# A change to a kernel

A Trainium2 kernel in Tile for eight cores. Each change is traced through the code before it is run; then its result is given, and at the end why.

## The inputs

From the reference program:

~~~python
D_MODEL = 1024
BATCH = 1
SEQ = 256
DEPTH = 1
CHUNK = 64
MEM_LEN = 256
CONV_DIM = D_MODEL
CONV_WIDTH = 3
SB_HEADS = 16
SB_HEAD_DIM = 64
SB_DIM = SB_HEADS * SB_HEAD_DIM
SB_BLOCK = 128
X_HEADS = 4
X_HEAD_DIM = 256
X_DIM = X_HEADS * X_HEAD_DIM
N_BRANCH = 3
D_FF = 4 * D_MODEL
EPS = 1e-6
IN_SPLITS = [CONV_DIM, CONV_DIM, CONV_DIM, SB_DIM, SB_DIM, SB_DIM, X_DIM, N_BRANCH * D_MODEL]
IN_COLS = int(sum(IN_SPLITS))
DEPTH_2 = 2
FOX_HEADS = 8
FOX_HEAD_DIM = 64
FOX_WIDTH = FOX_HEADS * FOX_HEAD_DIM
RET_HEADS = 4
RET_HEAD_DIM = 128
RET_WIDTH = RET_HEADS * RET_HEAD_DIM
MIX_WIDTH = FOX_WIDTH + RET_WIDTH
IN_COLS_2 = 3 * FOX_WIDTH + FOX_HEADS + 4 * RET_WIDTH
D_FF_2 = 4 * D_MODEL
Q_BLOCK = 128
RET_CHUNK = 128
ROPE_BASE = 10000.0
LN_EPS = 1e-5
GN_EPS = 1e-5
DEEPNORM_ALPHA = (2 * DEPTH_2) ** 0.25
DEEPNORM_BETA = (8 * DEPTH_2) ** -0.25
_drawn_inputs = setup_float32
def setup_float32(seed=0):
    out = dict(first_inputs(seed))
    for name, value in second_inputs(seed + 1).items():
        if name != "x":
            out[name + "_2"] = value
    return out
def setup_float32(seed=0):
    import zlib
    import numpy as np
    out = dict(_drawn_inputs(seed))
    spreads = {}
    factors = {'g_mix': 2.689,
     'g_mem': 8.0,
     'q_norm_g': 8.0,
     'k_norm_g': 8.0,
     'g_mlp': 3.034,
     'ret_gn_g_2': 8.0}
    for name, (base, spread) in spreads.items():
        noise = np.random.default_rng([zlib.crc32(name.encode()), seed]).standard_normal(out[name].shape)
        drawn = base * np.exp(spread * noise) if base else spread * noise
        out[name] = __import__('jax').numpy.asarray(drawn.astype(out[name].dtype))
    for name, factor in factors.items():
        out[name] = (out[name] * factor).astype(out[name].dtype)
    return out
def setup_inputs():
    return {k: jnp.asarray(v).astype(jnp.bfloat16) for k, v in setup_float32(0).items()}
~~~

## The kernel

This version passes the check below. Parts that the changes do not touch are left out, as marked.

~~~python
import numpy as np
from concourse import mybir
import concourse.bass as bass
A8 = ("core_a", "core_b", "hbm")
BF = mybir.dt.bfloat16
HF = mybir.dt.float16
F32 = mybir.dt.float32
ACT = mybir.ActivationFunctionType
OP = mybir.AluOpType
AX = mybir.AxisListType
ALPHA = (2 * 2) ** 0.25
def input_shard_spec():
    col = (None, None, A8)
    return {
        "w_conv_out": col, "w_sb_out": col, "w_x_out": col, "w_out": col,
        "w_up": col, "w_down": (None, A8, None),
        "w_out_2": col, "w_ff1_2": col, "w_ff2_2": (None, A8, None),
        "conv_w": col, "g_mlp": (None, A8), "b_forget_2": (None, A8),
        "ret_gn_g_2": (None, ("core_a", "core_b"), "hbm"),
    }
def _consts():
    i = np.arange(128)
    s, t = i[:, None], i[None, :]
    ident = (s == t).astype(np.float32)
    mask01 = (s < t).astype(np.float32)
    tri = -(s >= t).astype(np.float32)
    nones = -np.ones((128, 128), np.float32)
    perm = np.zeros((128, 128), np.float32)
    for m in range(64):
        perm[m + 64, m] = -1.0
        perm[m, m + 64] = 1.0
    half = 64
    inv = 10000.0 ** (-np.arange(half, dtype=np.float32) / half)
    ang = np.arange(256, dtype=np.float32)[:, None] * inv[None, :]
    cos = np.concatenate([np.cos(ang).T, np.cos(ang).T], 0)
    sin = np.concatenate([np.sin(ang).T, np.sin(ang).T], 0)
    ch = np.concatenate([ident, -nones, mask01, tri, nones, perm], 1)
    cr = np.concatenate([cos, sin], 1)
    foxneg = np.where(t > s, -1e30, 0.0)
    sbneg = np.where(s >= t, -1e30, 0.0)
    cbb = np.concatenate([ident, foxneg, sbneg], 1)
    cf = np.concatenate([(s <= t).astype(np.float32), np.ones((128, 128))], 1).astype(np.float32)
    dec = np.zeros((4, 128, 384), np.float32)
    for h in range(4):
        lg = np.log(1.0 - 2.0 ** (-5.0 - h))
        d0 = (t - s).astype(np.float64)
        d1 = d0 + 128
        b0 = np.where(d0 >= 0, np.exp(lg * np.maximum(d0, 0)), 0.0)
        b1 = np.exp(lg * d1)
        dec[h] = np.concatenate([b0, b1, b0], 1) * (128 ** -0.5)
    return ch, cr, cbb, cf, dec
def kernel(tc, ins, outs):
    import ml_dtypes
    nc = tc.nc
    out = outs[0]
    G = [list(range(8))]
    ch_np, cr_np, cbb_np, cf_np, dec_np = _consts()
    ch_d = nc.inline_tensor(ch_np.astype(np.float16), name="chf")
    cr_d = nc.inline_tensor(cr_np.astype(np.float16), name="crf")
    cbb_d = nc.inline_tensor(cbb_np.astype(ml_dtypes.bfloat16), name="cbf")
# ... lines 61 to 64 left out
    with es:
# ... lines 66 to 71 left out
        pm = es.enter_context(tc.tile_pool(name="pm", bufs=4, space=bass.MemoryType.PSUM))
        pa = es.enter_context(tc.tile_pool(name="pa", bufs=4, space=bass.MemoryType.PSUM))
        def W(name, shape, dt=BF, tag=None):
            return wp.tile(shape, dt, name=name, tag=tag or name)
        def T(name, shape, dt=F32, bufs=None, tag=None):
            if tag is None:
                if dt == F32 and list(shape) == [128, 256]:
                    tag, bufs = "f256", 8
                elif dt == F32 and shape[-1] in (384, 512) or list(shape) == [128, 2, 256] and dt == F32:
                    tag, bufs = "f512", 4
                elif shape[-1] <= 2:
                    bufs = bufs or 2
                else:
                    bufs = min(bufs or 2, 2)
            return tp.tile(shape, dt, name=name, tag=tag or name, **({"bufs": bufs} if bufs else {}))
        cnt = [0]
        def PM(shape, dt=F32):
            cnt[0] += 1
            return pm.tile(shape, dt, name="pm%d" % cnt[0], tag="mm")
        def PA(shape, dt=F32):
            cnt[0] += 1
            return pa.tile(shape, dt, name="pa%d" % cnt[0], tag="acc")
        def R(name, shape, dt=HF, tag=None):
            return ap_.tile(shape, dt, name=name, tag=tag or name)
        V, S, P, gp, sy = nc.vector, nc.scalar, nc.tensor, nc.gpsimd, nc.sync
        Uag = [R("uag%d" % i, [128, 8, 256]) for i in range(3)]
        Mag = R("mag", [128, 8, 256])
        X1ag = R("x1ag", [128, 8, 256])
        Sag = [R("sag%d" % i, [9, 512], F32) for i in range(3)]
        Sag = Sag + Sag[1:]
        PAg = R("pag", [128, 8, 256], BF)
        X2ag = [Uag[2], Uag[0]]
# ... lines 104 to 106 left out
        odd = pid % 2
        vec1 = W("vec1", [64, 128])
        vec2 = W("vec2", [32, 128])
        V.memset(vec1[:], 0.0)
        V.memset(vec2[:], 0.0)
        xt = T("xt", [128, 2, 1024], BF, bufs=4, tag="b4")
        xv = ins["x"][0].rearrange("(a p) n -> p a n", p=128)
        cbb = W("cbb", [128, 384])
        S.dma_start(out=xt[:, 0, :], in_=xv[:, 0, :])
        gp.dma_start(out=vec1[0:8, :], in_=ins["g_mix"][0].rearrange("(k p) -> k p", p=128))
        S.dma_start(out=cbb[:, 0:128], in_=cbb_d[:, 0:128])
        S.dma_start(out=xt[:, 1, :], in_=xv[:, 1, :])
        S.dma_start(out=cbb[:, 128:384], in_=cbb_d[:, 128:384])
        cb = W("cb", [128, 768], HF)
        gp.dma_start(out=cb[:], in_=ch_d[:, :])
        ident_b, foxneg, sbneg = cbb[:, 0:128], cbb[:, 128:256], cbb[:, 256:384]
        ident, ones_h, mask01, tri, nones, perm = [cb[:, i * 128:(i + 1) * 128] for i in range(6)]
        rows = {"g_mix": (0, 0)}
        nr = [8, 0]
        def vrow(name, ap, n, grp, w=128, eng=gp):
            vec = (vec1, vec2)[grp]
            eng.dma_start(out=vec[nr[grp]:nr[grp] + n, 0:w], in_=ap)
            rows[name] = (grp, nr[grp])
            nr[grp] += n
        vrow("g_mem", ins["g_mem"][0].rearrange("(k p) -> k p", p=128), 8, 0)
        vrow("qn", ins["q_norm_g"][0].rearrange("(k p) -> k p", p=128), 2, 0)
        vrow("kn", ins["k_norm_g"][0].rearrange("(k p) -> k p", p=128), 2, 0)
        vrow("conv_w", ins["conv_w"][0], 3, 0)
        vrow("g_mlp", ins["g_mlp"][:, :], 1, 0)
        w_in = ins["w_in"][0]
        def wsl(name, src, c0, n, eng=sy):
            t = W(name, [128, 8, n], tag={"w_sq": "s2a", "w_sk": "s2b", "w_sv": "s3", "w_ch": "s2c"}.get(name))
            eng.dma_start(out=t[:], in_=src[:, bass.ds(c0, n)].rearrange("(k p) n -> p k n", p=128))
            return t
# ... lines 141 to 145 left out
        sy.dma_start(out=mt[:], in_=mv_)
# ... lines 147 to 154 left out
        sy.dma_start(out=xl[:], in_=ins["x"][0][:, bass.ds(pid * 128, 128)].rearrange("(a p) n -> p a n", p=128))
        def wout(name, src, tag=None):
            t = W(name, [128, 8, 128], tag=tag)
            sy.dma_start(out=t[:], in_=src.rearrange("(p j) n -> p j n", p=128))
            return t
        def gate(t):
            gp.memset(t[0:1, 0, 0:1], 0.0)
        def wup(name, src, tag):
            t = W(name, [128, 8, 512], tag=tag)
            gate(t)
            for h in range(2):
                sy.dma_start(out=t[:, :, h * 256:(h + 1) * 256], in_=src[:, h * 256:(h + 1) * 256].rearrange("(p j) n -> p j n", p=128))
            return t
        def wdown(name, src, tag):
            t = W(name, [128, 4, 1024], tag=tag)
            gate(t)
            for h in range(2):
                sy.dma_start(out=t[:, :, h * 512:(h + 1) * 512], in_=src[:, h * 512:(h + 1) * 512].rearrange("(k p) n -> p k n", p=128))
            return t
        w_yo = {}
        for i in (1, 2, 0):
            w_yo[i] = wout("w_yo%d" % i, ins[("w_conv_out", "w_sb_out", "w_x_out")[i]][0])
        w_o = wout("w_o", ins["w_out"][0])
        for nm in ("ln1_g_2", "ln1_b_2", "ln2_g_2", "ln2_b_2"):
            vrow(nm, ins[nm][:, bass.ds(pid * 128, 128)], 2, 1, eng=sy)
        gbr = W("gbr", [1, 256])
        sy.dma_start(out=gbr[:, 0:128], in_=ins["ln2_g_2"][1:2, bass.ds(pid * 128, 128)])
        sy.dma_start(out=gbr[:, 128:256], in_=ins["ln2_b_2"][1:2, bass.ds(pid * 128, 128)])
# ... lines 183 to 194 left out
        d2 = [{}, {}]
        def pj(t, l, c0, n):
            sy.dma_start(out=t, in_=ins["w_in_2"][l][:, bass.ds(c0, n)].rearrange("(p j) n -> p j n", p=128))
        def load_ret(l):
            d = d2[l]
            d["rk"] = W("rk%d" % l, [128, 8, 128], tag="s2c" if l else "w_cc")
            gate(d["rk"])
            pj(d["rk"][:], l, 2056 + hd * 128, 128)
            d["rq"] = W("rq%d" % l, [128, 8, 128], tag="s2b" if l else "w_cb")
            gate(d["rq"])
            pj(d["rq"][:], l, 1544 + hd * 128, 128)
        def load_tok(l):
            d = d2[l]
            t = d["tok"] = W("tok%d" % l, [128, 8, 257], tag="s3" if l else "w_k")
            gate(t)
            pj(t[:, :, 0:64], l, 1024 + pid * 64, 64)
            pj(t[:, :, 64:128], l, 2568 + hd * 128 + (1 - odd) * 64, 64)
            pj(t[:, :, 128:192], l, 2568 + hd * 128 + odd * 64, 64)
            pj(t[:, :, 192:256], l, 3080 + pid * 64, 64)
            pj(t[:, :, 256:257], l, 1536 + pid, 1)
        def load_fqk(l):
            d = d2[l]
            d["fqk"] = W("fqk%d" % l, [128, 8, 128], tag="s2a" if l else "w_g0")
            gate(d["fqk"])
            pj(d["fqk"][:, :, 0:64], l, pid * 64, 64)
            pj(d["fqk"][:, :, 64:128], l, 512 + pid * 64, 64)
        def load_mlp(l):
            d = d2[l]
            t = d["o"] = W("wo2_%d" % l, [128, 8, 128], tag="w_g2" if l else "w_g1")
            gate(t)
            sy.dma_start(out=t[:], in_=ins["w_out_2"][l].rearrange("(p j) n -> p j n", p=128))
            d["f1"] = wup("wf1_%d" % l, ins["w_ff1_2"][l], "wup_a" if l else "wup_b")
            d["f2"] = wdown("wf2_%d" % l, ins["w_ff2_2"][l], "wdn_a" if l else "wdn_b")
        onesb = W("onesb", [128, 1])
        V.memset(onesb[:], 1.0)
        ones9 = W("ones9", [9, 128], F32)
        V.memset(ones9[:], 1.0)
        eps5 = W("eps5", [128, 1], F32)
        V.memset(eps5[:], 1e-5)
        zero = W("zero", [128, 1], F32)
        V.memset(zero[:], 0.0)
        one = W("one", [128, 1], F32)
        V.memset(one[:], 1.0)
        mhalf = W("mhalf", [128, 2], F32)
        V.memset(mhalf[:], -0.5)
        one11 = W("one11", [1, 128])
        V.memset(one11[:], 1.0)
# ... lines 242 to 248 left out
        fkA = W("fkA", [97, 256], HF)
        def act(o, i, f, bias=None, scale=1.0, **kw):
            S.activation(o, i, f, bias=bias if bias is not None else zero[0:i.shape[0], :], scale=scale, **kw)
        def copyS(o, i, scale=1.0):
            S.activation(o, i, ACT.Copy, scale=scale)
        def mm(o, l, r, start, stop):
            P.matmul(o, l, r, start=start, stop=stop, skip_group_check=True)
        def preload():
            w_ = T("pre", [128, 1], F32, bufs=1)
            act(w_[:], one[:], ACT.Exp)
        vt1 = W("vt1", [128, 64], F32)
        vt2 = W("vt2", [128, 32], F32)
        def vcol(name, k=0):
            g, c = rows[name]
            return (vt1, vt2)[g][:, c + k:c + k + 1]
        for i, e in enumerate((1e-6, 1e-5, 1e-5)):
            gp.memset(Sag[i][:, 0:256], 0.0)
            gp.memset(Sag[i][:, 256:512], e)
        gp.memset(z2[:], 0.0)
        gp.memset(zt[:], 0.0)
        gp.memset(fqA[:], 0.0)
        gp.memset(fqA[64:65, :], 16.0)
        gp.memset(fqA[96:97, :], 16.0)
        cc = es.enter_context(tc.collective(
            replica_groups=G, shared_outs=[t[:] for t in Uag + [Mag, X1ag, PAg]] + [t[0:8, :] for t in Sag[:3]], sems=30))
        semi = [0]
        def bcast(sends, acq, after=None):
            s = cc.sems[semi[0]]
            semi[0] += 1
            tot = 0
            for o, i, pat in sends:
                tot += cc.remote_dma_broadcast_einops(o, i, remote_sem=s, **pat)
            if after:
                after()
            cc.wait_inc(s, tot, acquire=[a for a in acq])
        AGP = dict(repeat="R (a b) f -> S (R a) b f", sizes={"b": 8})
        def ag(dst, src, after=None):
            bcast([(dst, src, AGP)], [dst], after)
        def keep_warm(t, n):
            ps = PM([128, 256])
            for _ in range(n):
                mm(ps[:], ident, t, True, True)
        def diag_bc(col2):
            ps = PM([128, 256])
            for a in range(2):
                dg = T("dg", [128, 128], HF, bufs=4, tag="dg")
                V.tensor_scalar(dg[:], ident, col2[:, a:a + 1], None, OP.mult)
                mm(ps[:, a * 128:(a + 1) * 128], ones_h, dg[:], True, True)
            return ps
        def proj(w, x, n0=0, n=128, po=0, ps=None, stop=True):
            ps = PM([128, 256]) if ps is None else ps
            for k in range(8):
                mm(ps[po:po + n, 0:256] if len(ps.shape) == 2 else ps, w[:, k, n0:n0 + n], x[:, k, :], k == 0, stop and k == 7)
            return ps
        def transpose_in(tok, gname, name, engs):
            xg = T(name, [128, 8, 256], HF, bufs=4, tag="b4")
            for kk in range(2):
# ... lines 306 to 339 left out
        def sb_z(ps, hp, first, last):
            mm(ps[:, 0:256], kT[hp, 0:128], qT[hp, :], first, last)
            mm(ps[:, 256:384], kT[hp, 128:256], qT[hp, 128:256], False, last)
# ... lines 343 to 439 left out
        rq = T("rqx", [128, 2], F32, bufs=1)
# ... lines 441 to 443 left out
        ch = T("ch", [128, 256], F32, bufs=1)
# ... lines 445 to 459 left out
        pbs, nbs, sms = [], [], []
# ... lines 461 to 500 left out
        ag(Uag[2][:], oX[:])
        uC = R("uC", [128, 256])
        V.tensor_tensor(uC[:], cb_ps[:], y[:], OP.mult)
        hold = {}
        def up1():
            hold["w_up"] = wup("w_up", ins["w_up"][0], "wup_a")
        ag(Uag[0][:], uC[:], up1)
        gt = R("gt", [128, 3, 256], F32)
        for i in range(3):
# ... lines 510 to 532 left out
        def gate3(t):
            gp.memset(t[0:1, 0:1], 0.0)
# ... lines 535 to 546 left out
        def dn1():
            hold["w_dn"] = wdown("w_dn", ins["w_down"][0], "wdn_a")
# ... lines 549 to 551 left out
        def stats_send(xgs, xf, ln, dst, after=None):
            xs = T("xs", [128, 2, 256], BF, bufs=2)
            act(xs[:, 1, :], xf, ACT.Square)
            if ln:
                V.tensor_copy(xs[:, 0, :], xf)
            else:
                gp.memset(xs[:, 0, :], 0.0)
            st_ps = PM([1, 512])
            mm(st_ps[:], mean1[:], xs[:].rearrange("p a f -> p (a f)"), True, True)
            st = T("st", [1, 512], F32, bufs=1)
            copyS(st[:], st_ps[:])
            sg = Sag[sidx[0]]
            sidx[0] += 1
            sends = [(sg[0:8, :], st[:], dict(repeat="R p f -> S (R p) f"))]
            if dst is not None:
                sends = [(dst[:], xgs, AGP)] + sends
            bcast(sends, ([dst[:]] if dst is not None else []) + [sg[0:8, :]], after)
            return sg
        def ln_a(sg, mean=True):
            m_ps = PM([128, 2, 2])
            for q in range(0 if mean else 1, 2):
                for a in range(2):
                    P.matmul(m_ps[:, q, a:a + 1], sg[:, q * 256 + a * 128:q * 256 + (a + 1) * 128], ones9[:, 0:1], start=True, stop=True)
            if not mean:
                r1 = T("r1", [128, 2], F32, bufs=1)
                V.reciprocal(r1[:], m_ps[:, 1, :])
                return r1
            nmu = T("tnm", [128, 2], F32)
            V.tensor_scalar(nmu[:], m_ps[:, 0, :], -1.0, None, OP.mult)
            v = T("tvar", [128, 2], F32)
            V.tensor_tensor(v[:], nmu[:], nmu[:], OP.mult)
            V.scalar_tensor_tensor(v[:], m_ps[:, 1, :], 1.0, v[:], OP.mult, OP.subtract)
            rs = T("trs", [128, 2], F32)
            gp.tensor_tensor(rs[:], v[:], mhalf[:], OP.pow)
            return nmu, v, rs
        def ln_b(st):
            nmu, v, rs = st
            V.tensor_copy(zt[:, :, 0], nmu[:])
            V.tensor_tensor(zt[:, :, 32], v[:], rs[:], OP.mult)
            z_ps = PM([33, 256], HF)
            for a in range(2):
                P.transpose(z_ps[:, a * 128:(a + 1) * 128], zt[:, a, :], ident)
            ms = T("ms", [33, 256], HF, bufs=2)
            V.tensor_copy(ms[:], z_ps[:])
            return ms
        def ln_c(st, sg):
            r_ps = diag_bc(st[2])
            rstd = T("rstd", [128, 256], F32)
            copyS(rstd[:], r_ps[:])
            u_ps = PM([128, 256])
            P.matmul(u_ps[:], ones9[:], sg[:, 0:256], start=True, stop=True)
            mu = T("mu", [128, 256], F32)
            copyS(mu[:], u_ps[:])
            return mu, rstd
        def colsum(z, w, n, name):
            ps = PM([33, n])
            for j in range(8):
                mm(ps[:], z[:, j, :], w[:, j, 0:n], j == 0, j == 7)
            t = T(name, [33, n], HF, bufs=1)
            V.tensor_copy(t[:], ps[:])
            return t
        def mlp(xag, w1, w2_, cs, sg, wait_fn, after=None):
            hid = T("hid", [128, 4, 256], BF, bufs=1)
            ups = [PM([128, 2, 256]) for _ in range(2)]
            st = ms = None
            def up(m):
                for j in range(8):
                    mm(ups[m // 2][:, m % 2, :], w1[:, j, m * 128:(m + 1) * 128], xag[:, j, :], j == 0 and m % 2 == 0, j == 7 and cs is None)
            def evac(i):
                rl = T("rl", [128, 2, 256], F32)
                act(rl[:], ups[i][:], ACT.Relu)
                V.tensor_tensor(hid[:, 2 * i:2 * i + 2, :], rl[:], rl[:], OP.mult)
            def corr(m):
                mm(ups[m // 2][:, m % 2, :], cs[:, m * 128:(m + 1) * 128], ms[:], False, True)
            up(0)
            if cs is not None:
                st = ln_a(sg)
            up(1)
            if cs is None:
                evac(0)
                st = ln_a(sg, False)
            up(2)
            if cs is not None:
                ms = ln_b(st)
            up(3)
            if cs is not None:
                for m in range(4):
                    corr(m)
                    if m == 1:
                        evac(0)
            evac(1)
            part = T("part", [128, 8, 256], BF, bufs=4, tag="b4")
            accs = [PA([128, 2, 256]) for _ in range(4)]
            for n in range(8):
                for k in range(2):
                    mm(accs[n % 4][:, n // 4, :], w2_[:, k, n * 128:(n + 1) * 128], hid[:, k, :], k == 0 and n < 4, False)
            for n in range(8):
                for k in range(2, 4):
                    mm(accs[n % 4][:, n // 4, :], w2_[:, k, n * 128:(n + 1) * 128], hid[:, k, :], False, k == 3)
                if n % 2:
                    V.tensor_copy(part[:, n, :], accs[n % 4][:, n // 4, :])
                else:
                    copyS(part[:, n, :], accs[n % 4][:, n // 4, :])
            bcast([(PAg[:], part[:], dict(rearrange="R p S f -> S p R f"))], [PAg[:]], after)
            wait_fn(st)
            ps = PM([128, 256])
            for r in range(8):
                mm(ps[:], ident_b, PAg[:, r, :], r == 0, r == 7)
            return ps
        ps = PM([128, 256])
        for j in range(8):
            mm(ps[:], w_o[:, j, :], Mag[:, j, :], j == 0, j == 7)
        xgs = T("xgs", [128, 256], HF)
        V.scalar_tensor_tensor(xgs[:], ps[:], gh[:], x0g[:], OP.mult, OP.add)
        x1 = R("x1", [128, 256], F32)
        V.scalar_tensor_tensor(x1[:], ps[:], 0.5, x0[:], OP.mult, OP.add)
        def l0a():
            load_ret(0)
            load_tok(0)
        sg = stats_send(xgs[:], x1[:], False, X1ag, l0a)
        keep_warm(xgs[:], 8)
        bfb = W("bfb", [128, 2], F32)
        gnt = W("gnt", [128, 2], F32)
        gbt = [W("gb1_0", [128, 8, 33]), W("gb1_1", [128, 8, 33]), W("gb2_0", [128, 8, 33])]
        GB = {}
        def setup_late():
# ... lines 678 to 697 left out
            V.tensor_scalar(gnt[:], gn_ps[:], 0.5, None, OP.mult)
        def ga_col(nm, l):
            i = ("ln1_g_2", "ln1_b_2", "ln2_g_2", "ln2_b_2").index(nm)
            return GB["a"][:, 2 * i + l:2 * i + l + 1]
        r2m = R("r2m", [128, 256], F32)
        def wait0(r1):
            r_ps = diag_bc(r1)
            copyS(r2m[:], r_ps[:])
            setup_late()
            keep_warm(hold["x"], 6)
        late = {}
        def l0b():
            load_fqk(0)
            late["c"] = late_consts()
        hold["x"] = xgs[:]
        ps = mlp(X1ag, hold["w_up"], hold["w_dn"], None, sg, wait0, l0b)
        crt, cf, dec = late["c"]
        cosT, sinT = crt[:, 0:256], crt[:, 256:512]
        triu, ones_f = cf[:, 0:128], cf[:, 128:256]
        t = T("t", [128, 256], F32)
        V.tensor_tensor(t[:], ps[:], r2m[:], OP.mult)
        x2b = R("x2b", [128, 256])
        V.tensor_tensor(x2b[:], t[:], x1[:], OP.add)
        x2 = R("x2", [128, 256], F32)
        V.tensor_tensor(x2[:], t[:], x1[:], OP.add)
        ag(X2ag[0][:], x2b[:], lambda: load_mlp(0))
        keep_warm(x2b[:], 10)
        aY = R("aY", [128, 256], F32)
        aYg = R("aYg", [128, 256], F32)
        xin = X2ag[0]
        sgn = None
        css = None
        for l in range(2):
# ... lines 731 to 737 left out
                if norm and a == 0:
                    lst = ln_a(sgn)
            rtk = lst[2] if norm else None
            kq_ps = PM([128, 2, 256])
            for i, nm in ((1, "rk"), (0, "rq")):
                for j in range(8):
                    mm(kq_ps[:, i, :], d[nm][:, j, :], xin[:, j, :], j == 0 and i == 1, j == 7 and not norm)
# ... lines 745 to 751 left out
            for a in range(2):
                V.scalar_tensor_tensor(fl[:, a:a + 1], tk_ps[a][:, 256:257], rtk[:, a:a + 1] if norm else 1.0, bfb[:, l:l + 1], OP.mult, OP.add)
            fa = T("fa", [128, 2], F32)
            act(fa[:], fl[:], ACT.Abs)
            act(fa[:], fa[:], ACT.Exp, scale=-1.0)
            qk = T("rqk", [128, 2, 256], HF, bufs=1)
            copyS(qk[:], kq_ps[:])
            act(fa[:], fa[:], ACT.Ln, bias=one[:])
            preload()
            fqk_ps = PM([128, 256])
            for j in range(8):
# ... lines 763 to 809 left out
            mm(ro_ps[:, 1, :], inn[:, 256:384], tv[:, 1, 64:192], False, True)
            copyS(fkA[64:97, :], z_ps[64:97, :])
            if norm:
                mu, rstd = ln_c(lst, sgn)
                V.scalar_tensor_tensor(fqA[0:64, :], fqk_ps[0:64, :], 0.125, rstd[0:64, :], OP.mult, OP.mult)
                V.tensor_tensor(fkA[0:64, :], fqk_ps[64:128, :], rstd[64:128, :], OP.mult)
            else:
# ... lines 817 to 822 left out
                mm(s_ps[:, 0:n], fqA[:, a * 128:(a + 1) * 128], fkA[:, 0:n], True, False)
                mm(s_ps[:, a * 128:n], ident_b, foxneg, False, True)
                fss.append(s_ps)
            cs1 = colsum(gbt[l], d["f1"], 512, "cs1")
            bst = T("gbst", [128, 2, 6], F32, bufs=1)
            gmv = T("gmv", [128, 2, 2], F32, bufs=1)
            for a in range(2):
                V.bn_stats(bst[:, a, :], ro_ps[:, a, :])
                V.bn_aggr(gmv[:, a, :], bst[:, a, :])
            gs = T("gs", [128, 2], F32)
            if norm:
                V.tensor_tensor(gs[:], gmv[:, :, 1], rtk[:], OP.mult)
                V.tensor_tensor(gs[:], gs[:], rtk[:], OP.mult)
                V.tensor_scalar(gs[:], gs[:], 1e-5, None, OP.add)
            else:
                V.tensor_scalar(gs[:], gmv[:, :, 1], 1e-5, None, OP.add)
            gp.tensor_tensor(gs[:], gs[:], mhalf[:], OP.pow)
            if norm:
                gp.tensor_tensor(gs[:], gs[:], rtk[:], OP.mult)
            sgt = T("sgt", [128, 2, 64], F32, bufs=1)
            act(sgt[:], rgt[:], ACT.Tanh, scale=0.5)
            V.scalar_tensor_tensor(sgt[:], sgt[:], 1.0, rgt[:], OP.add, OP.mult)
            yv = T("yv", [128, 2, 64], F32, bufs=1)
            for a in range(2):
                V.scalar_tensor_tensor(yv[:, a, :], ro_ps[:, a, 64:128], gmv[:, a, 0:1], sgt[:, a, :], OP.subtract, OP.mult)
            mix = T("mix", [128, 256], HF, bufs=2)
            mr_ps = PA([128, 256], HF)
            yh = T("yh", [128, 2, 64], HF, bufs=1)
            for a in range(2):
                V.tensor_scalar(yh[:, a, :], yv[:, a, :], gs[:, a:a + 1], None, OP.mult)
                P.transpose(mr_ps[64:128, a * 128:(a + 1) * 128], yh[:, a, :], ident)
            S.activation(mix[64:128, :], mr_ps[64:128, :], ACT.Copy, scale=gnt[64:128, l:l + 1])
            for a in range(2):
                n = (a + 1) * 128
                nb = T("fnb", [128, 1], F32, bufs=2)
                V.tensor_reduce(nb[:], fss[a][:, 0:n], AX.X, OP.max, negate=True)
                p = T("fp", [128, 256], HF, bufs=2)
                sm = T("fsm", [128, 1], F32, bufs=2)
                act(p[:, 0:n], fss[a][:, 0:n], ACT.Exp, bias=nb[:], accum_out=sm[:])
                V.reciprocal(sm[:], sm[:])
                V.tensor_scalar(p[:, 0:n], p[:, 0:n], sm[:], None, OP.mult)
                fps.append(p)
            fpt_ps = PM([128, 384], HF)
            P.transpose(fpt_ps[:, 0:128], fps[0][:, 0:128], ident)
            P.transpose(fpt_ps[:, 128:256], fps[1][:, 0:128], ident)
            P.transpose(fpt_ps[:, 256:384], fps[1][:, 128:256], ident)
            fpT = T("fpT", [128, 384], HF, bufs=1)
            V.tensor_copy(fpT[:], fpt_ps[:])
            fo_ps = PM([64, 256])
            mm(fo_ps[:], tv[:, 0, 0:64], fpT[:, 0:256], True, False)
            mm(fo_ps[:, 128:256], tv[:, 1, 0:64], fpT[:, 256:384], False, True)
            V.tensor_copy(mix[0:64, :], fo_ps[:])
            MX = Mag
            bcast([(MX[64:128], mix[64:128, :], AGP), (MX[0:64], mix[0:64, :], AGP)], [MX[:]])
            if norm:
                V.tensor_tensor(aY[:], xr2[:], mu[:], OP.subtract)
                V.tensor_tensor(aY[:], aY[:], rstd[:], OP.mult)
                V.tensor_scalar(aY[:], aY[:], ga_col("ln2_g_2", 0), ga_col("ln2_b_2", 0), OP.mult, OP.add)
            else:
                V.tensor_scalar(aY[:], x2[:], ALPHA, None, OP.mult)
            V.tensor_scalar(aYg[:], aY[:], vcol("ln1_g_2", l), None, OP.mult)
            keep_warm(mix[:], 8)
            ps = PM([128, 256])
            for j in range(8):
                mm(ps[:], d["o"][:, j, :], MX[:, j, :], j == 0, j == 7)
            xgs = T("xgs", [128, 256], HF)
            V.scalar_tensor_tensor(xgs[:], ps[:], vcol("ln1_g_2", l), aYg[:], OP.mult, OP.add)
            xr = R("xr1_%d" % l, [128, 256], F32, tag="xr1")
            V.tensor_tensor(xr[:], ps[:], aY[:], OP.add)
            def nxt():
                if l == 0:
                    load_ret(1)
                    load_tok(1)
            sg = stats_send(xgs[:], xr[:], True, X1ag, nxt)
            keep_warm(xgs[:], 8)
            y1 = T("y1", [128, 256], F32)
            y1g = T("y1g", [128, 256], F32)
            rs2 = T("rs2", [128, 256], F32)
            lst_m = {}
            def wait1(st):
                mu, rstd = ln_c(st, sg)
                V.tensor_tensor(y1[:], xr[:], mu[:], OP.subtract)
                V.tensor_tensor(y1[:], y1[:], rstd[:], OP.mult)
                act(rs2[:], rstd[:], ACT.Square)
                V.tensor_scalar(y1[:], y1[:], ga_col("ln1_g_2", l), ga_col("ln1_b_2", l), OP.mult, OP.add)
                V.tensor_scalar(y1g[:], y1[:], vcol("ln2_g_2", l), None, OP.mult)
                if l == 0:
                    lst_m["css"] = {nm: colsum(gbt[2], d2[1][nm], n, "cs" + nm) for nm, n in (("rq", 128), ("rk", 128), ("tok", 257))}
                else:
                    keep_warm(xgs[:], 6)
            ps = mlp(X1ag, d["f1"], d["f2"], cs1, sg, wait1, (lambda: load_fqk(1)) if l == 0 else None)
            css = lst_m.get("css")
            t = T("t", [128, 256], F32)
            V.tensor_tensor(t[:], ps[:], rs2[:], OP.mult)
            xgs = T("xgs", [128, 256], HF)
            V.scalar_tensor_tensor(xgs[:], t[:], vcol("ln2_g_2", l), y1g[:], OP.mult, OP.add)
            xr2 = R("xr2_%d" % l, [128, 256], F32, tag="xr2")
            V.tensor_tensor(xr2[:], t[:], y1[:], OP.add)
            if l == 0:
                sgn = stats_send(xgs[:], xr2[:], True, X2ag[1], lambda: load_mlp(1))
                css["fqk"] = colsum(gbt[2], d2[1]["fqk"], 128, "csfqk")
                keep_warm(xgs[:], 6)
                xin = X2ag[1]
            else:
# ... lines 927 to 942 left out
~~~

## The check

Each version is built for the chip and then run in the instruction-level simulator with its race detector on. The run must end, and the outputs must be finite and agree with the reference within bounds. A version can fail by a data race, a semaphore race, a deadlock, NaN or inf, wrong values, a read of memory that it has not written, or a refusal by the build. The simulator fills memory that was never written with NaN and refuses most reads of bytes that still belong to an earlier tile. Tile gives a tile its slot at its first write; tiles of one tag take their slots in the order in which the code first writes them, while other ready work may be reordered; a deadlock over slots is found when the kernel is built.

## Change 1, to the kernel above

~~~diff
--- before.py
+++ after.py
@@ -40,6 +40,11 @@
     sbneg = np.where(s >= t, -1e30, 0.0)
     cbb = np.concatenate([ident, foxneg, sbneg], 1)
     cf = np.concatenate([(s <= t).astype(np.float32), np.ones((128, 128))], 1).astype(np.float32)
+    sel = np.zeros((17, 130), np.float32)
+    sel[0:16:2, 0] = 1.0
+    sel[1:17:2, 1] = 1.0
+    sel[16, 1] = 1.0
+    sel[0:16:2, 2:130] = 1.0
     dec = np.zeros((4, 128, 384), np.float32)
     for h in range(4):
         lg = np.log(1.0 - 2.0 ** (-5.0 - h))
@@ -48,13 +53,14 @@
         b0 = np.where(d0 >= 0, np.exp(lg * np.maximum(d0, 0)), 0.0)
         b1 = np.exp(lg * d1)
         dec[h] = np.concatenate([b0, b1, b0], 1) * (128 ** -0.5)
-    return ch, cr, cbb, cf, dec
+    return ch, cr, cbb, cf, dec, sel
 def kernel(tc, ins, outs):
     import ml_dtypes
     nc = tc.nc
     out = outs[0]
     G = [list(range(8))]
-    ch_np, cr_np, cbb_np, cf_np, dec_np = _consts()
+    ch_np, cr_np, cbb_np, cf_np, dec_np, sel_np = _consts()
+    sel_d = nc.inline_tensor(sel_np, name="csel")
     ch_d = nc.inline_tensor(ch_np.astype(np.float16), name="chf")
     cr_d = nc.inline_tensor(cr_np.astype(np.float16), name="crf")
     cbb_d = nc.inline_tensor(cbb_np.astype(ml_dtypes.bfloat16), name="cbf")
@@ -97,7 +103,7 @@
         Uag = [R("uag%d" % i, [128, 8, 256]) for i in range(3)]
         Mag = R("mag", [128, 8, 256])
         X1ag = R("x1ag", [128, 8, 256])
-        Sag = [R("sag%d" % i, [9, 512], F32) for i in range(3)]
+        Sag = [R("sag%d" % i, [17, 256], F32) for i in range(3)]
         Sag = Sag + Sag[1:]
         PAg = R("pag", [128, 8, 256], BF)
         X2ag = [Uag[2], Uag[0]]
@@ -107,6 +113,7 @@
         odd = pid % 2
         vec1 = W("vec1", [64, 128])
         vec2 = W("vec2", [32, 128])
+        sel = W("sel", [17, 130], F32)
         V.memset(vec1[:], 0.0)
         V.memset(vec2[:], 0.0)
         xt = T("xt", [128, 2, 1024], BF, bufs=4, tag="b4")
@@ -133,6 +140,7 @@
         vrow("kn", ins["k_norm_g"][0].rearrange("(k p) -> k p", p=128), 2, 0)
         vrow("conv_w", ins["conv_w"][0], 3, 0)
         vrow("g_mlp", ins["g_mlp"][:, :], 1, 0)
+        gp.dma_start(out=sel[:], in_=sel_d[:, :])
         w_in = ins["w_in"][0]
         def wsl(name, src, c0, n, eng=sy):
             t = W(name, [128, 8, n], tag={"w_sq": "s2a", "w_sk": "s2b", "w_sv": "s3", "w_ch": "s2c"}.get(name))
@@ -175,6 +183,10 @@
         for i in (1, 2, 0):
             w_yo[i] = wout("w_yo%d" % i, ins[("w_conv_out", "w_sb_out", "w_x_out")[i]][0])
         w_o = wout("w_o", ins["w_out"][0])
+        w_up = W("w_up", [128, 8, 512], tag="wup_a")
+        def load_up(h):
+            sy.dma_start(out=w_up[:, :, h * 256:(h + 1) * 256], in_=ins["w_up"][0][:, h * 256:(h + 1) * 256].rearrange("(p j) n -> p j n", p=128))
+        load_up(0)
         for nm in ("ln1_g_2", "ln1_b_2", "ln2_g_2", "ln2_b_2"):
             vrow(nm, ins[nm][:, bass.ds(pid * 128, 128)], 2, 1, eng=sy)
         gbr = W("gbr", [1, 256])
@@ -227,14 +239,14 @@
             d["f2"] = wdown("wf2_%d" % l, ins["w_ff2_2"][l], "wdn_a" if l else "wdn_b")
         onesb = W("onesb", [128, 1])
         V.memset(onesb[:], 1.0)
-        ones9 = W("ones9", [9, 128], F32)
-        V.memset(ones9[:], 1.0)
         eps5 = W("eps5", [128, 1], F32)
         V.memset(eps5[:], 1e-5)
         zero = W("zero", [128, 1], F32)
         V.memset(zero[:], 0.0)
         one = W("one", [128, 1], F32)
         V.memset(one[:], 1.0)
+        ecst = W("ecst", [128, 2], F32)
+        V.memset(ecst[:], float(np.float32(np.e)))
         mhalf = W("mhalf", [128, 2], F32)
         V.memset(mhalf[:], -0.5)
         one11 = W("one11", [1, 128])
@@ -262,15 +274,14 @@
             g, c = rows[name]
             return (vt1, vt2)[g][:, c + k:c + k + 1]
         for i, e in enumerate((1e-6, 1e-5, 1e-5)):
-            gp.memset(Sag[i][:, 0:256], 0.0)
-            gp.memset(Sag[i][:, 256:512], e)
+            gp.memset(Sag[i][:], e)
         gp.memset(z2[:], 0.0)
         gp.memset(zt[:], 0.0)
         gp.memset(fqA[:], 0.0)
         gp.memset(fqA[64:65, :], 16.0)
         gp.memset(fqA[96:97, :], 16.0)
         cc = es.enter_context(tc.collective(
-            replica_groups=G, shared_outs=[t[:] for t in Uag + [Mag, X1ag, PAg]] + [t[0:8, :] for t in Sag[:3]], sems=30))
+            replica_groups=G, shared_outs=[t[:] for t in Uag + [Mag, X1ag, PAg]] + [t[0:16, :] for t in Sag[:3]], sems=30))
         semi = [0]
         def bcast(sends, acq, after=None):
             s = cc.sems[semi[0]]
@@ -501,9 +512,10 @@
         ag(Uag[2][:], oX[:])
         uC = R("uC", [128, 256])
         V.tensor_tensor(uC[:], cb_ps[:], y[:], OP.mult)
-        hold = {}
+        hold = {"w_up": w_up}
         def up1():
-            hold["w_up"] = wup("w_up", ins["w_up"][0], "wup_a")
+            gp.memset(w_up[0:1, 0, 256:257], 0.0)
+            load_up(1)
         ag(Uag[0][:], uC[:], up1)
         gt = R("gt", [128, 3, 256], F32)
         for i in range(3):
@@ -556,31 +568,33 @@
                 V.tensor_copy(xs[:, 0, :], xf)
             else:
                 gp.memset(xs[:, 0, :], 0.0)
+            if dst is not None:
+                keep_warm(xgs, 3)
             st_ps = PM([1, 512])
             mm(st_ps[:], mean1[:], xs[:].rearrange("p a f -> p (a f)"), True, True)
             st = T("st", [1, 512], F32, bufs=1)
             copyS(st[:], st_ps[:])
             sg = Sag[sidx[0]]
             sidx[0] += 1
-            sends = [(sg[0:8, :], st[:], dict(repeat="R p f -> S (R p) f"))]
+            sends = [(sg[0:16, :], st[:], dict(repeat="R p (q f) -> S (R q p) f", sizes={"q": 2}))]
             if dst is not None:
                 sends = [(dst[:], xgs, AGP)] + sends
-            bcast(sends, ([dst[:]] if dst is not None else []) + [sg[0:8, :]], after)
+            bcast(sends, ([dst[:]] if dst is not None else []) + [sg[0:16, :]], after)
             return sg
         def ln_a(sg, mean=True):
             m_ps = PM([128, 2, 2])
-            for q in range(0 if mean else 1, 2):
-                for a in range(2):
-                    P.matmul(m_ps[:, q, a:a + 1], sg[:, q * 256 + a * 128:q * 256 + (a + 1) * 128], ones9[:, 0:1], start=True, stop=True)
+            for a in range(2):
+                P.matmul(m_ps[:, a, :], sg[:, a * 128:(a + 1) * 128], sel[:, 0:2], start=True, stop=True)
             if not mean:
                 r1 = T("r1", [128, 2], F32, bufs=1)
-                V.reciprocal(r1[:], m_ps[:, 1, :])
-                return r1
+                V.tensor_copy(r1[:], m_ps[:, :, 1])
+                gp.tensor_tensor(r1[:], r1[:], mhalf[:], OP.pow)
+                return None, None, r1
             nmu = T("tnm", [128, 2], F32)
-            V.tensor_scalar(nmu[:], m_ps[:, 0, :], -1.0, None, OP.mult)
+            V.tensor_scalar(nmu[:], m_ps[:, :, 0], -1.0, None, OP.mult)
             v = T("tvar", [128, 2], F32)
             V.tensor_tensor(v[:], nmu[:], nmu[:], OP.mult)
-            V.scalar_tensor_tensor(v[:], m_ps[:, 1, :], 1.0, v[:], OP.mult, OP.subtract)
+            V.scalar_tensor_tensor(v[:], m_ps[:, :, 1], 1.0, v[:], OP.mult, OP.subtract)
             rs = T("trs", [128, 2], F32)
             gp.tensor_tensor(rs[:], v[:], mhalf[:], OP.pow)
             return nmu, v, rs
@@ -594,15 +608,17 @@
             ms = T("ms", [33, 256], HF, bufs=2)
             V.tensor_copy(ms[:], z_ps[:])
             return ms
-        def ln_c(st, sg):
+        def bc_rstd(st):
             r_ps = diag_bc(st[2])
             rstd = T("rstd", [128, 256], F32)
             copyS(rstd[:], r_ps[:])
+            return rstd
+        def bc_mu(sg):
             u_ps = PM([128, 256])
-            P.matmul(u_ps[:], ones9[:], sg[:, 0:256], start=True, stop=True)
+            P.matmul(u_ps[:], sel[:, 2:130], sg[:], start=True, stop=True)
             mu = T("mu", [128, 256], F32)
             copyS(mu[:], u_ps[:])
-            return mu, rstd
+            return mu
         def colsum(z, w, n, name):
             ps = PM([33, n])
             for j in range(8):
@@ -614,31 +630,32 @@
             hid = T("hid", [128, 4, 256], BF, bufs=1)
             ups = [PM([128, 2, 256]) for _ in range(2)]
             st = ms = None
-            def up(m):
-                for j in range(8):
+            def up(m, js=range(8)):
+                for j in js:
                     mm(ups[m // 2][:, m % 2, :], w1[:, j, m * 128:(m + 1) * 128], xag[:, j, :], j == 0 and m % 2 == 0, j == 7 and cs is None)
+            def corr(m):
+                mm(ups[m // 2][:, m % 2, :], cs[:, m * 128:(m + 1) * 128], ms[:], False, True)
             def evac(i):
                 rl = T("rl", [128, 2, 256], F32)
-                act(rl[:], ups[i][:], ACT.Relu)
-                V.tensor_tensor(hid[:, 2 * i:2 * i + 2, :], rl[:], rl[:], OP.mult)
-            def corr(m):
-                mm(ups[m // 2][:, m % 2, :], cs[:, m * 128:(m + 1) * 128], ms[:], False, True)
+                for q in range(2):
+                    V.scalar_tensor_tensor(rl[:, q, :], ups[i][:, q, :], 0.0, rstd[:], OP.max, OP.mult)
+                act(hid[:, 2 * i:2 * i + 2, :], rl[:], ACT.Square)
             up(0)
-            if cs is not None:
-                st = ln_a(sg)
+            st = ln_a(sg, cs is not None)
             up(1)
-            if cs is None:
-                evac(0)
-                st = ln_a(sg, False)
             up(2)
             if cs is not None:
                 ms = ln_b(st)
-            up(3)
+            rstd = bc_rstd(st)
+            up(3, range(4))
             if cs is not None:
-                for m in range(4):
-                    corr(m)
-                    if m == 1:
-                        evac(0)
+                corr(0)
+                corr(1)
+            evac(0)
+            up(3, range(4, 8))
+            if cs is not None:
+                corr(2)
+                corr(3)
             evac(1)
             part = T("part", [128, 8, 256], BF, bufs=4, tag="b4")
             accs = [PA([128, 2, 256]) for _ in range(4)]
@@ -653,7 +670,7 @@
                 else:
                     copyS(part[:, n, :], accs[n % 4][:, n // 4, :])
             bcast([(PAg[:], part[:], dict(rearrange="R p S f -> S p R f"))], [PAg[:]], after)
-            wait_fn(st)
+            wait_fn(rstd)
             ps = PM([128, 256])
             for r in range(8):
                 mm(ps[:], ident_b, PAg[:, r, :], r == 0, r == 7)
@@ -669,7 +686,7 @@
             load_ret(0)
             load_tok(0)
         sg = stats_send(xgs[:], x1[:], False, X1ag, l0a)
-        keep_warm(xgs[:], 8)
+        keep_warm(xgs[:], 3)
         bfb = W("bfb", [128, 2], F32)
         gnt = W("gnt", [128, 2], F32)
         gbt = [W("gb1_0", [128, 8, 33]), W("gb1_1", [128, 8, 33]), W("gb2_0", [128, 8, 33])]
@@ -699,11 +716,10 @@
         def ga_col(nm, l):
             i = ("ln1_g_2", "ln1_b_2", "ln2_g_2", "ln2_b_2").index(nm)
             return GB["a"][:, 2 * i + l:2 * i + l + 1]
-        r2m = R("r2m", [128, 256], F32)
         def wait0(r1):
-            r_ps = diag_bc(r1)
-            copyS(r2m[:], r_ps[:])
             setup_late()
+            w_ = T("lnw", [128, 1], F32, bufs=1)
+            act(w_[:], one[:], ACT.Ln)
             keep_warm(hold["x"], 6)
         late = {}
         def l0b():
@@ -714,14 +730,15 @@
         crt, cf, dec = late["c"]
         cosT, sinT = crt[:, 0:256], crt[:, 256:512]
         triu, ones_f = cf[:, 0:128], cf[:, 128:256]
-        t = T("t", [128, 256], F32)
-        V.tensor_tensor(t[:], ps[:], r2m[:], OP.mult)
         x2b = R("x2b", [128, 256])
-        V.tensor_tensor(x2b[:], t[:], x1[:], OP.add)
+        V.tensor_tensor(x2b[:], ps[:], x1[:], OP.add)
         x2 = R("x2", [128, 256], F32)
-        V.tensor_tensor(x2[:], t[:], x1[:], OP.add)
-        ag(X2ag[0][:], x2b[:], lambda: load_mlp(0))
-        keep_warm(x2b[:], 10)
+        V.tensor_tensor(x2[:], ps[:], x1[:], OP.add)
+        def l0c():
+            load_mlp(0)
+            load_ret(1)
+        ag(X2ag[0][:], x2b[:], l0c)
+        keep_warm(x2b[:], 12)
         aY = R("aY", [128, 256], F32)
         aYg = R("aYg", [128, 256], F32)
         xin = X2ag[0]
@@ -738,6 +755,9 @@
                 if norm and a == 0:
                     lst = ln_a(sgn)
             rtk = lst[2] if norm else None
+            rtk2 = T("rtk2", [128, 2], F32)
+            if norm:
+                gp.tensor_tensor(rtk2[:], rtk[:], rtk[:], OP.mult)
             kq_ps = PM([128, 2, 256])
             for i, nm in ((1, "rk"), (0, "rq")):
                 for j in range(8):
@@ -752,11 +772,11 @@
             for a in range(2):
                 V.scalar_tensor_tensor(fl[:, a:a + 1], tk_ps[a][:, 256:257], rtk[:, a:a + 1] if norm else 1.0, bfb[:, l:l + 1], OP.mult, OP.add)
             fa = T("fa", [128, 2], F32)
-            act(fa[:], fl[:], ACT.Abs)
-            act(fa[:], fa[:], ACT.Exp, scale=-1.0)
+            V.scalar_tensor_tensor(fa[:], fl[:], -1.0, fl[:], OP.mult, OP.min)
+            gp.tensor_tensor(fa[:], ecst[:], fa[:], OP.pow)
             qk = T("rqk", [128, 2, 256], HF, bufs=1)
+            act(fa[:], fa[:], ACT.Ln, bias=one[:])
             copyS(qk[:], kq_ps[:])
-            act(fa[:], fa[:], ACT.Ln, bias=one[:])
             preload()
             fqk_ps = PM([128, 256])
             for j in range(8):
@@ -810,7 +830,8 @@
             mm(ro_ps[:, 1, :], inn[:, 256:384], tv[:, 1, 64:192], False, True)
             copyS(fkA[64:97, :], z_ps[64:97, :])
             if norm:
-                mu, rstd = ln_c(lst, sgn)
+                rstd = bc_rstd(lst)
+                mu = bc_mu(sgn)
                 V.scalar_tensor_tensor(fqA[0:64, :], fqk_ps[0:64, :], 0.125, rstd[0:64, :], OP.mult, OP.mult)
                 V.tensor_tensor(fkA[0:64, :], fqk_ps[64:128, :], rstd[64:128, :], OP.mult)
             else:
@@ -823,57 +844,76 @@
                 mm(s_ps[:, 0:n], fqA[:, a * 128:(a + 1) * 128], fkA[:, 0:n], True, False)
                 mm(s_ps[:, a * 128:n], ident_b, foxneg, False, True)
                 fss.append(s_ps)
-            cs1 = colsum(gbt[l], d["f1"], 512, "cs1")
+            cs_ps = PM([33, 512])
+            def cs_part(js):
+                for j in js:
+                    mm(cs_ps[:], gbt[l][:, j, :], d["f1"][:, j, :], j == 0, j == 7)
+            cs_part(range(3))
             bst = T("gbst", [128, 2, 6], F32, bufs=1)
             gmv = T("gmv", [128, 2, 2], F32, bufs=1)
+            gs = T("gs", [128, 2], F32)
+            sgt = T("sgt", [128, 2, 64], F32, bufs=1)
+            yv = T("yv", [128, 2, 64], F32, bufs=1)
+            yh = T("yh", [128, 2, 64], HF, bufs=1)
+            mix = T("mix", [128, 256], HF, bufs=2)
+            nbs, sms, fps = [], [], []
+            def fmax(a):
+                nb = T("fnb", [128, 1], F32, bufs=2)
+                V.tensor_reduce(nb[:], fss[a][:, 0:(a + 1) * 128], AX.X, OP.max, negate=True)
+                p = T("fp", [128, 256], HF, bufs=2)
+                sm = T("fsm", [128, 1], F32, bufs=2)
+                act(p[:, 0:(a + 1) * 128], fss[a][:, 0:(a + 1) * 128], ACT.Exp, bias=nb[:], accum_out=sm[:])
+                sms.append(sm)
+                fps.append(p)
+            def fscale(a):
+                n = (a + 1) * 128
+                V.reciprocal(sms[a][:], sms[a][:])
+                V.tensor_scalar(fps[a][:, 0:n], fps[a][:, 0:n], sms[a][:], None, OP.mult)
+            act(sgt[:], rgt[:], ACT.Tanh, scale=0.5)
             for a in range(2):
                 V.bn_stats(bst[:, a, :], ro_ps[:, a, :])
+            for a in range(2):
                 V.bn_aggr(gmv[:, a, :], bst[:, a, :])
-            gs = T("gs", [128, 2], F32)
             if norm:
-                V.tensor_tensor(gs[:], gmv[:, :, 1], rtk[:], OP.mult)
-                V.tensor_tensor(gs[:], gs[:], rtk[:], OP.mult)
+                V.tensor_tensor(gs[:], gmv[:, :, 1], rtk2[:], OP.mult)
                 V.tensor_scalar(gs[:], gs[:], 1e-5, None, OP.add)
             else:
                 V.tensor_scalar(gs[:], gmv[:, :, 1], 1e-5, None, OP.add)
             gp.tensor_tensor(gs[:], gs[:], mhalf[:], OP.pow)
             if norm:
                 gp.tensor_tensor(gs[:], gs[:], rtk[:], OP.mult)
-            sgt = T("sgt", [128, 2, 64], F32, bufs=1)
-            act(sgt[:], rgt[:], ACT.Tanh, scale=0.5)
+            fmax(1)
             V.scalar_tensor_tensor(sgt[:], sgt[:], 1.0, rgt[:], OP.add, OP.mult)
-            yv = T("yv", [128, 2, 64], F32, bufs=1)
             for a in range(2):
                 V.scalar_tensor_tensor(yv[:, a, :], ro_ps[:, a, 64:128], gmv[:, a, 0:1], sgt[:, a, :], OP.subtract, OP.mult)
-            mix = T("mix", [128, 256], HF, bufs=2)
+            fmax(0)
+            for a in range(2):
+                V.tensor_scalar(yh[:, a, :], yv[:, a, :], gs[:, a:a + 1], None, OP.mult)
+            fscale(1)
             mr_ps = PA([128, 256], HF)
-            yh = T("yh", [128, 2, 64], HF, bufs=1)
-            for a in range(2):
-                V.tensor_scalar(yh[:, a, :], yv[:, a, :], gs[:, a:a + 1], None, OP.mult)
+            for a in range(2):
                 P.transpose(mr_ps[64:128, a * 128:(a + 1) * 128], yh[:, a, :], ident)
             S.activation(mix[64:128, :], mr_ps[64:128, :], ACT.Copy, scale=gnt[64:128, l:l + 1])
-            for a in range(2):
-                n = (a + 1) * 128
-                nb = T("fnb", [128, 1], F32, bufs=2)
-                V.tensor_reduce(nb[:], fss[a][:, 0:n], AX.X, OP.max, negate=True)
-                p = T("fp", [128, 256], HF, bufs=2)
-                sm = T("fsm", [128, 1], F32, bufs=2)
-                act(p[:, 0:n], fss[a][:, 0:n], ACT.Exp, bias=nb[:], accum_out=sm[:])
-                V.reciprocal(sm[:], sm[:])
-                V.tensor_scalar(p[:, 0:n], p[:, 0:n], sm[:], None, OP.mult)
-                fps.append(p)
+            fscale(0)
             fpt_ps = PM([128, 384], HF)
-            P.transpose(fpt_ps[:, 0:128], fps[0][:, 0:128], ident)
             P.transpose(fpt_ps[:, 128:256], fps[1][:, 0:128], ident)
             P.transpose(fpt_ps[:, 256:384], fps[1][:, 128:256], ident)
+            P.transpose(fpt_ps[:, 0:128], fps[0][:, 0:128], ident)
             fpT = T("fpT", [128, 384], HF, bufs=1)
             V.tensor_copy(fpT[:], fpt_ps[:])
             fo_ps = PM([64, 256])
             mm(fo_ps[:], tv[:, 0, 0:64], fpT[:, 0:256], True, False)
             mm(fo_ps[:, 128:256], tv[:, 1, 0:64], fpT[:, 256:384], False, True)
             V.tensor_copy(mix[0:64, :], fo_ps[:])
+            cs_part(range(3, 8))
+            cs1 = T("cs1", [33, 512], HF, bufs=1)
+            V.tensor_copy(cs1[:], cs_ps[:])
             MX = Mag
-            bcast([(MX[64:128], mix[64:128, :], AGP), (MX[0:64], mix[0:64, :], AGP)], [MX[:]])
+            def tok1():
+                if l == 0:
+                    load_tok(1)
+                    load_fqk(1)
+            bcast([(MX[64:128], mix[64:128, :], AGP), (MX[0:64], mix[0:64, :], AGP)], [MX[:]], tok1)
             if norm:
                 V.tensor_tensor(aY[:], xr2[:], mu[:], OP.subtract)
                 V.tensor_tensor(aY[:], aY[:], rstd[:], OP.mult)
@@ -881,7 +921,7 @@
             else:
                 V.tensor_scalar(aY[:], x2[:], ALPHA, None, OP.mult)
             V.tensor_scalar(aYg[:], aY[:], vcol("ln1_g_2", l), None, OP.mult)
-            keep_warm(mix[:], 8)
+            keep_warm(mix[:], 4)
             ps = PM([128, 256])
             for j in range(8):
                 mm(ps[:], d["o"][:, j, :], MX[:, j, :], j == 0, j == 7)
@@ -890,37 +930,33 @@
             xr = R("xr1_%d" % l, [128, 256], F32, tag="xr1")
             V.tensor_tensor(xr[:], ps[:], aY[:], OP.add)
             def nxt():
-                if l == 0:
-                    load_ret(1)
-                    load_tok(1)
+                pass
             sg = stats_send(xgs[:], xr[:], True, X1ag, nxt)
-            keep_warm(xgs[:], 8)
+            if l == 0:
+                css = {nm: colsum(gbt[2], d2[1][nm], n, "cs" + nm) for nm, n in (("tok", 257), ("fqk", 128))}
+            else:
+                keep_warm(xgs[:], 6)
             y1 = T("y1", [128, 256], F32)
             y1g = T("y1g", [128, 256], F32)
-            rs2 = T("rs2", [128, 256], F32)
-            lst_m = {}
-            def wait1(st):
-                mu, rstd = ln_c(st, sg)
+            def wait1(rstd):
+                mu = bc_mu(sg)
                 V.tensor_tensor(y1[:], xr[:], mu[:], OP.subtract)
                 V.tensor_tensor(y1[:], y1[:], rstd[:], OP.mult)
-                act(rs2[:], rstd[:], ACT.Square)
                 V.tensor_scalar(y1[:], y1[:], ga_col("ln1_g_2", l), ga_col("ln1_b_2", l), OP.mult, OP.add)
                 V.tensor_scalar(y1g[:], y1[:], vcol("ln2_g_2", l), None, OP.mult)
+                w_ = T("lnw", [128, 1], F32, bufs=1)
+                act(w_[:], one[:], ACT.Ln)
                 if l == 0:
-                    lst_m["css"] = {nm: colsum(gbt[2], d2[1][nm], n, "cs" + nm) for nm, n in (("rq", 128), ("rk", 128), ("tok", 257))}
+                    css.update({nm: colsum(gbt[2], d2[1][nm], n, "cs" + nm) for nm, n in (("rq", 128), ("rk", 128))})
                 else:
                     keep_warm(xgs[:], 6)
-            ps = mlp(X1ag, d["f1"], d["f2"], cs1, sg, wait1, (lambda: load_fqk(1)) if l == 0 else None)
-            css = lst_m.get("css")
-            t = T("t", [128, 256], F32)
-            V.tensor_tensor(t[:], ps[:], rs2[:], OP.mult)
+            ps = mlp(X1ag, d["f1"], d["f2"], cs1, sg, wait1)
             xgs = T("xgs", [128, 256], HF)
-            V.scalar_tensor_tensor(xgs[:], t[:], vcol("ln2_g_2", l), y1g[:], OP.mult, OP.add)
+            V.scalar_tensor_tensor(xgs[:], ps[:], vcol("ln2_g_2", l), y1g[:], OP.mult, OP.add)
             xr2 = R("xr2_%d" % l, [128, 256], F32, tag="xr2")
-            V.tensor_tensor(xr2[:], t[:], y1[:], OP.add)
+            V.tensor_tensor(xr2[:], ps[:], y1[:], OP.add)
             if l == 0:
                 sgn = stats_send(xgs[:], xr2[:], True, X2ag[1], lambda: load_mlp(1))
-                css["fqk"] = colsum(gbt[2], d2[1]["fqk"], 128, "csfqk")
                 keep_warm(xgs[:], 6)
                 xin = X2ag[1]
             else:
~~~

### Trace

1. The hunks in order.
- `_consts`, `sel_d`, `sel`: a new fp32 [17,130] selection matrix, loaded on the gpsimd queue.
- `Sag`: [9,512] becomes [17,256]; the memset fills everything with `e`; the shared part is rows 0:16.
- `w_up`: tile written early under tag `wup_a`, one half loaded at the start, the other in `up1`.
- `ones9` removed, `ecst` added.
- `stats_send`, `ln_a`: new row layout, `sel` as moving operand, `keep_warm` added; the no-mean path uses pow.
- `ln_c` split into `bc_rstd` and `bc_mu`.
- `mlp`: scales by `rstd` before the square; `up(3)` split; corrections interleaved.
- `wait0`, `wait1`, `r2m`, `rs2`: scaling after the MLP removed; Ln preload added.
- `l0c`, `tok1`, `nxt`: loads for layer 1 moved earlier, tags s2c, s2b, s3, s2a.
- Layer loop: `rtk2`, the new `fa`, `cs_ps` held over the softmax, the softmax split into `fmax` and `fscale`, transposes reordered, `css` moved.

2. Statistics layout. `st` is [1,512]; `"R p (q f) -> S (R q p) f"` with q=2 puts rank R, half q on row 2R+q. Rank 0 fills rows 0 and 1, rank 3 rows 6 and 7, rank 7 rows 14 and 15. `sel[0:16:2, 0]` takes the even rows (means); `sel[1:17:2, 1]` takes 1,3,...,15, and `sel[16, 1]` adds the epsilon row. Row 16 is written by `gp.memset(Sag[i][:], e)` and lies outside the shared rows. Columns 2:130 take even rows only. Every row carries a weight 0 or 1 and finite data. The layout agrees with the old sums.

3. `ln_a`: does the second `start=True` destroy `m_ps[:, 0, :]`? Both matmuls write one bank, a=0 columns 0:2, a=1 columns 2:4. The Trainium skill's PSUM page says that the first matmul of a group clears the bits, not the data, over the bank. Nothing accumulates later, so the values stand. Reads `m_ps[:, :, 0]` and `[:, :, 1]` match the transposed order [128,a,q]. The pow runs on gpsimd after a copy to SBUF `r1`, so no gpsimd operand is in PSUM. Closed.

4. `mlp` algebra. Before, relu(u)² was multiplied by 1/var at the end; now `max(u,0)*rstd` is squared, which equals relu(u)²·rstd², and `part` carries it. In `wait0` the old factor `r2m` is gone, in `wait1` `rs2` is gone, and the consumers read `ps` directly. `rstd` is per token, on the free dimension, so it commutes with the sums over features. `evac(0)` follows `corr(0)` and `corr(1)`; `evac(1)` follows `up(3, range(4, 8))`, `corr(2)` and `corr(3)`. With `cs` None, j=7 carries the stop. `rstd` is assigned before the first `evac` call. Values hold.

5. `w_up`: half 0 lands in columns 0:256 by `load_up(0)`. `up1` memsets one element at column 256 and then loads 256:512, which overwrites it. All 512 columns are written before `up(0)`, and Tile orders them. Closed.

6. Moved loads: `css` needs `tok` and `fqk` of layer 1, loaded in `tok1`, and `rk`, `rq`, loaded in `l0c`; the sums come later in code. `load_mlp(1)` stays after layer 0's MLP. `fa`: `min(-fl, fl)` is -|fl|, and e to that power is the old exp; `ecst` holds e in all 256 entries. `rtk2` is read only under `norm`, where it is written. Closed.

7. `cs_ps`: one PM slot held from `cs_part(range(3))` to the copy after `fo_ps`. `cs_part` starts at j=0 and stops at j=7 in its own bank, and its matmuls (3, then 5) lose no bits, since the interleaved matmuls write other tiles. Do four PM slots suffice? The kind of `s_ps` is in left-out lines; at worst `fss[0]`, `fss[1]`, `cs_ps` and `fpt_ps` are four, and `fo_ps` takes a slot released once the exponentials have read it. No wait cycle shows.

8. The softmax. The new line is `nbs, sms, fps = [], [], []`, and `fmax` ends with `sms.append(sm)` and `fps.append(p)`. The calls come as `fmax(1)`, then `fmax(0)`, then `fscale(1)`, then `fscale(0)`. Does the list index equal `a`? Trip one, `fmax(1)`: its `p` gets columns 0:256 and is appended at index 0. Trip two, `fmax(0)`: its `p` gets columns 0:128 only and is appended at index 1. So `fps[0]` is the tile of query block 1, and `fps[1]` that of block 0, `sms` likewise. The old loop appended a=0 first.

9. Following it: `fscale(1)` has n=256 and runs `V.tensor_scalar(fps[1][:, 0:256], fps[1][:, 0:256], sms[1][:], ...)`. `fps[1]` is block 0's tile; only `p[:, 0:128]` was written by the Exp. Does any line write columns 128:256 of that tile first? The only writers are the `act` in `fmax` and the `tensor_scalar` itself, in place. None does. The read takes bytes that this tile never wrote: NaN filling on a fresh `fp` slot in layer 0, or an earlier tile's bytes otherwise.

10. Consequences: `fscale(0)` scales only 0:128 of block 1's tile, then `P.transpose(fpt_ps[:, 256:384], fps[1][:, 128:256], ident)` moves the bad columns into `fpT`, and `fo_ps` spreads them. Even with finite bytes there the two query blocks would be swapped, so the values would be wrong too.

11. Weighing. The index swap happens on every schedule, at layer 0, since it is fixed when the Python lists are built. The first harm in program order is the read of 128 unwritten columns in `fscale(1)`, ahead of any comparison of values. A NaN report is the nearest alternative, if the read itself is let through; wrong values come after that. The forecast is a failure as a read of unwritten memory.

Verdict before the run: it reads memory that it has not written, or goes out of bounds (chance of passing: 3 in 100).

### Result

The version read memory that it had not written, or went out of bounds.

~~~text
concourse.bass_interp.WorkerFailure: Worker process crashed during simulation: 1 (exit code 1), 2 (exit code 1), 3 (exit code 1), 4 (exit code 1), 5 (exit code 1), 6 (exit code 1), 7 (exit code 1), 8 (exit code 1)
Worker 1 raised RuntimeError: Attempt to read data for sbuf tensor fp_1069 (id: 178) accessed memory that's partially uninitialized
(The other workers' errors are in this exception's `raised`, and on stderr.)
~~~

## Trying a fix

Steps 8 and 9 found this. Worker 1's sbuf tensor `fp_1069`, "partially uninitialized", is the tile of `fmax(0)`: 128 of 256 columns written, then read at full width by `fscale(1)` as `fps[1]`. Storing `sms` and `fps` by `a` keeps the chosen call order.

~~~diff
--- before.py
+++ after.py
@@ -857,5 +857,5 @@
             yh = T("yh", [128, 2, 64], HF, bufs=1)
             mix = T("mix", [128, 256], HF, bufs=2)
-            nbs, sms, fps = [], [], []
+            sms, fps = [None] * 2, [None] * 2
             def fmax(a):
                 nb = T("fnb", [128, 1], F32, bufs=2)
@@ -864,6 +864,6 @@
                 sm = T("fsm", [128, 1], F32, bufs=2)
                 act(p[:, 0:(a + 1) * 128], fss[a][:, 0:(a + 1) * 128], ACT.Exp, bias=nb[:], accum_out=sm[:])
-                sms.append(sm)
-                fps.append(p)
+                sms[a] = sm
+                fps[a] = p
             def fscale(a):
                 n = (a + 1) * 128
~~~

`fscale(1)` now reads the tile whose 256 columns the Exp wrote, `fscale(0)` reads 128 written columns, and the three transposes take the intended query blocks. No tile, slot or write order changes, and the failing version had already been built, so a slot deadlock is unlikely. What remains is a fault that the crash hid: a remote-write race around `Sag`, or wrong values from the moved rstd scaling or the new pow lines. Steps 2, 4 and 6 hold, so a pass is likely. Chance of passing: 88 in 100.

The patched version passed the check.

The run confirms that filling both lists by block lets the patched version pass, moved loads and new statistics layout included; it was not run on a chip. The patch cures the fault: the pairing of index and tile changes, while the call order `fmax(1)`, `fmax(0)`, `fscale(1)`, `fscale(0)` stays. It gives up no overlap, adds no order, and drops only the unused `nbs`. The printed lines show no second place to mend.

## Why change 1 failed

The rule comes from the stated check: most reads of bytes that the tile has not written are refused. In the old kernel the loop ran a=0 then a=1, so append order matched the index.

By the code alone, the result would be wrong on a chip too: `fo_ps` gets the two query blocks exchanged, one of them carrying stale columns. Not run on a chip.

The trace in hindsight. The forecast was right, by the right cause. Steps 8 and 9 decided it: they traced the two `fmax` calls and `fscale(1)` by hand.

Step 7 rested on left-out lines: the kind of the `s_ps` tile is not printed. Step 6 went by the code order of the moved loads and did not count their tag slots. The patched version keeps these parts and passed, so in the simulator the PM slots, the moved loads, the new statistics layout and the MLP algebra hold together. No second fault showed; the swapped values of step 10 are cured by the same lines.

To carry over. When a reordering makes calls run in a different order from their index, check whether any list they fill by `append` is later read by that index, and compare the columns each entry had written with those read.
